# A change to a kernel

A Trainium2 kernel in raw Bass. Each change is traced through the code before it is run; then its result is given, and at the end why.

## The inputs

From the reference program:

~~~python
D_MODEL = 1024
BATCH = 1
SEQ = 1024
DEPTH = 1
DA_HEADS = 4
DA_HEAD_DIM = 64
DA_V_DIM = 2 * DA_HEAD_DIM
DA_QK_WIDTH = DA_HEADS * 2 * DA_HEAD_DIM
DA_WIDTH = DA_HEADS * DA_V_DIM
Q_BLOCK = 128
HB_HEADS = 4
HB_HEAD_DIM = 64
HB_WIDTH = HB_HEADS * HB_HEAD_DIM
MAX_NEG_LOGIT = 80.0
GC_HEADS = 4
GC_KEY_DIM = 32
GC_VAL_DIM = 64
GC_KEY_WIDTH = GC_HEADS * GC_KEY_DIM
GC_WIDTH = GC_HEADS * GC_VAL_DIM
GC_GATE_RANK = 16
GC_GATE_NORMALIZER = 16.0
CHUNK = 64
N_BRANCH = 3
D_FF = 4 * D_MODEL
N_MOD = 6
EPS = 1e-6
IN_SIZES = (DA_QK_WIDTH, DA_QK_WIDTH, DA_WIDTH,
            HB_WIDTH, HB_WIDTH, HB_WIDTH, HB_WIDTH, HB_WIDTH,
            GC_KEY_WIDTH, GC_KEY_WIDTH, GC_WIDTH, GC_WIDTH,
            GC_GATE_RANK, GC_GATE_RANK,
            N_BRANCH * D_MODEL)
D_IN = (2 * DA_QK_WIDTH + DA_WIDTH + 5 * HB_WIDTH + 2 * GC_KEY_WIDTH + 2 * GC_WIDTH
        + 2 * GC_GATE_RANK + N_BRANCH * D_MODEL)
DEPTH_2 = 2
HEAD_DIM = 64
ROPE_THETA = 500000.0
GRID_W = 64
def setup_inputs(seed=0):
    out = dict(first_inputs(seed))
    for name, value in second_inputs(seed + 1).items():
        if name != "x":
            out[name + "_2"] = value
    return out
def setup_inputs(seed=0):
    import zlib
    import numpy as np
    out = dict(_drawn_inputs(seed))
    spreads = {}
    factors = {'diff_subln_g': 4.325,
     'hgrn_norm_g': 4.165,
     'gla_gate_b': 4.848,
     'gla_norm_g': 4.706,
     'norm_mix_2': 2.85,
     'even_gmlp_norm_2': 4.384,
     'even_b_spatial_2': 4.292,
     'odd_cq_norm_2': 8.0,
     'odd_ckv_norm_2': 8.0,
     'odd_dq_norm_2': 8.0,
     'odd_dk_norm_2': 8.0,
     'final_norm_2': 2.837}
    for name, (base, spread) in spreads.items():
        noise = np.random.default_rng([zlib.crc32(name.encode()), seed]).standard_normal(out[name].shape)
        drawn = base * np.exp(spread * noise) if base else spread * noise
        out[name] = __import__('jax').numpy.asarray(drawn.astype(out[name].dtype))
    for name, factor in factors.items():
        out[name] = (out[name] * factor).astype(out[name].dtype)
    return out
~~~

## The kernel

This version passes the check below. Parts that the changes do not touch are left out, as marked.

~~~python
import concourse.bass as bass
from concourse import mybir
from concourse.alu_op_type import AluOpType as ALU
from contextlib import ExitStack
import numpy as np
F32 = mybir.dt.float32
F32R = mybir.dt.float32r
U32 = mybir.dt.uint32
U8 = mybir.dt.uint8
ACT = mybir.ActivationFunctionType
AX = mybir.AxisListType
P = 128
S = 1024
D = 1024
NT = S // P
KD = D // P
HALF = 512
EPS = 1e-6
SLOT = KD * HALF
RING = 4
MLA_W, MLA_AT = 8 * 320, 10
LOWEST = -3.0e38
EVEN_W = KD * 3 * P
LINE = 128
# ... lines 25 to 38 stand in the diff
        return tile
    def ps(self, name, shape):
        return self.ctx.enter_context(self.nc.psum_tensor(f"{self.name}_{name}", shape, F32))
# ... lines 42 to 48 stand in the diff
        self.eng, self.sem, self.n, self.base = eng, sem, 0, 0
    def __call__(self, ins):
        ins.then_inc(self.sem, 1)
        self.n += 1
        self.eng.wait_ge(self.sem, self.base + self.n)
    def turn(self, i, per):
        self.start, self.per, self.base = self.n, per, i * per
    def turned(self, turns):
        assert self.n - self.start == self.per, (self.n - self.start, self.per)
        self.n, self.base = self.start + self.per * turns, 0
class Ring:
    def __init__(self, nc, ctx, w_all):
        self.w, self.total = w_all, w_all.shape[0]
        self.buf, self.buf_r = twin_buffer(nc, ctx, "ring", [P, RING, SLOT])
        self.ready = [ctx.enter_context(nc.semaphore(f"slot_ready{j}")) for j in range(RING)]
        self.free = ctx.enter_context(nc.semaphore("slots_free"))
        self.issued = self.used = self.shift = 0
        self.limit = self.total
    def skip(self, count):
        assert self.issued == self.used
# ... lines 69 to 74 left out
    def wait(self, eng, g, i=0, per=0):
        assert per % RING == 0
# ... lines 77 to 79 left out
    def feed(self, sp, upto=None):
        upto = min(self.used + RING if upto is None else upto, self.limit - self.shift)
        def load(g, row, freed):
            if freed is not None:
                sp.wait_ge(self.free, freed)
            sp.dma_start(self.buf[:, g % RING, :], self.w[row, :, :]).then_inc(self.ready[g % RING], 16)
        while self.issued < upto:
# ... lines 87 to 95 left out
            else:
                load(g, g + self.shift, g - RING + 1 if g >= RING else None)
                self.issued += 1
def fill_up(nc, ctx, name, size):
    if size % LINE:
        ctx.enter_context(nc.sbuf_tensor(f"{name}_fill", [P, LINE - size % LINE], U8))
def twin_buffer(nc, ctx, name, shape):
    with nc.sbuf_tensor(f"{name}_r", shape, F32R) as reduced:
        pass
    return ctx.enter_context(nc.sbuf_tensor(name, shape, F32)), reduced
# ... lines 106 to 108 left out
def three_passes(pe, out, left, right, start, stop):
    (lh, ll), (rh, rl) = left, right
# ... lines 111 to 113 left out
def mod_norm_stage(nc, m):
    with Stage(nc, "mod") as st:
# ... lines 116 to 132 left out
        block = st.block()
# ... lines 134 to 260 left out
def start(eng, *sems):
    for s in sems:
# ... lines 263 to 275 left out
    def __init__(self, st, units, maps, scale, bias=None):
# ... lines 277 to 414 left out
def gemm_stage(nc, m, one, one_low, one_high, keys_by_class, table):
    with Stage(nc, "even_gemm") as st:
        NS, WIDE, NB = 6, 3 * P, 2
        N, SIZE, HEADS = NS * NT, KD * WIDE, 2 * NB
        VW = WIDE - NB * P
        more, more_r = twin_buffer(nc, st.ctx, "even_more", [P, 2, SIZE])
# ... lines 421 to 441 left out
        block = st.block()
        @block.sync
        def _(sp):
            def load(s_):
                sp.dma_start(w_raw[s_ % RING], m["w_even"][s_, :, :]).then_inc(w_in[s_ % RING], 16)
            load(1)
            for t_, src in params:
                sp.dma_start(t_[:], src).then_inc(par_in, 16)
            for s_ in range(2, RING):
                load(s_)
# ... lines 452 to 458 left out
            for n in range(N + 1):
                later = RING + n // NT - 1
                if n % NT == 0 and RING <= later < NS:
                    sp.wait_ge(done, (later - RING + 1) * NT)
                    load(later)
# ... lines 464 to 583 left out
def odd_gemm_stage(nc, m):
    with Stage(nc, "odd_gemm") as st:
        QR, KR, RO = 256, 128, 32
        LOW, WIDE, NB, HEADS, VW = QR + KR + RO, 3 * P + 64, 3, 6, 64
        N = 2 * NT
# ... lines 589 to 633 left out
        block = st.block()
# ... lines 635 to 678 left out
        def _(pe):
# ... lines 680 to 692 left out
            def add_rows(t):
                if t >= 1:
                    pe.wait_ge(added, t)
                for half in range(2):
                    cols = slice(half * HALF, (half + 1) * HALF)
                    for j, y_ in enumerate((y_high, y_low)):
# ... lines 699 to 820 left out
        def _(dve):
# ... lines 822 to 857 left out
            def low_norm(t):
# ... lines 859 to 865 left out
                for j, (of, g) in enumerate(((slice(0, QR), gcq), (slice(QR, QR + KR), gckv))):
# ... lines 867 to 926 left out
QK_W = 3 * S + HALF
def load_grouped(m, sp, qk, pair, sem):
    for what, of in ((0, 16 + 3 * (pair // 2) + pair % 2), (1, 16 + 3 * (pair // 2) + 2)):
        sp.dma_start(qk[:, pair % 2, what * S:(what + 1) * S], m["qkT"][of, :, :]).then_inc(sem, 16)
def mla_gemm_stage(nc, m, slot, qk, qk_low, qk_high):
    with Stage(nc, "mla_gemm") as st:
        G, W, RO = 4, 96, 32
        PAIR_AT, BOTH = 3, slice(0, 2 * S)
        N = 2 * NT
# ... lines 936 to 949 left out
        block = st.block()
        @block.sync
        def _(sp):
            sp.dma_start(cos[:], m["cos_mla"]).then_inc(par_in, 16)
            sp.dma_start(sin[:], m["sin_mla"]).then_inc(par_in, 16)
            load_grouped(m, sp, qk, 0, pair_in)
# ... lines 956 to 997 left out
        def _(act):
            for n in range(N + 1):
# ... lines 1000 to 1015 left out
                if n == PAIR_AT:
                    act.wait_ge(pair_in, 32)
                    act.activation(qk_high[:, 0, BOTH], qk[:, 0, BOTH], ACT.Copy).then_inc(pair_cast, 1)
        @block.vector
        def _(dve):
            step = Steps(dve, stepped)
            dve.wait_ge(par_in, 32)
            for n in range(N):
# ... lines 1024 to 1030 left out
                if n == PAIR_AT + 1:
                    dve.wait_ge(pair_cast, 1)
                    dve.tensor_tensor(qk_low[:, 0, BOTH], qk[:, 0, BOTH], qk_high[:, 0, BOTH].bitcast(F32), ALU.subtract)\
                       .then_inc(pair_split, 1)
            dve.wait_ge(pair_split, 1)
def heads_stage(nc, m, qk, qk_low, qk_high):
    with Stage(nc, "heads") as st:
        GROUPED, PAIRS = 4, 8
        N = PAIRS * NT
# ... lines 1040 to 1058 left out
        LOADS = [0, 2, 2, 2, 6, 6, 6, 6]
# ... lines 1060 to 1066 left out
        block = st.block()
        @block.sync
        def _(sp):
            for p in range(PAIRS):
# ... lines 1071 to 1073 left out
                if latent(p):
                    g, j = divmod(p - GROUPED, 2)
                    for a in range(2):
                        sp.dma_start(qk[:, b, a * S:(a + 1) * S], m["qkT"][5 * g + 2 * a + j, :, :]).then_inc(qk_in[b], 16)
                    for hd in range(2):
                        for half in range(2):
                            r = 64 * hd + 32 * half
                            sp.dma_start(qk[r:r + 32, b, QR], m["qkT"][5 * g + 4, 64 * j + 32 * hd:64 * j + 32 * hd + 32, :])\
                              .then_inc(qk_in[b], 16)
                            if p == GROUPED:
                                sp.dma_start(qk[r:r + 32, 0, KR], m["qkT"][10, 0:32, half * HALF:(half + 1) * HALF])\
                                  .then_inc(kr_in, 16)
                elif p:
                    load_grouped(m, sp, qk, p, qk_in[b])
# ... lines 1088 to 1095 left out
        def _(pe):
            for n in range(-1, N + 1):
                if n + 1 < N:
# ... lines 1099 to 1108 left out
                    for half in range(2):
                        cols = slice(half * HALF, (half + 1) * HALF)
                        for j, (q_, k_) in enumerate(passes):
# ... lines 1112 to 1117 left out
                    if mla:
                        (qh, kh), (ql, kl) = ((t_[:, b, QR][:, toks], t_[:, 0, KR]) for t_ in (qk_high, qk_low))
                        for j, (q_, k_) in enumerate(((qh, kh), (qh, kl), (ql, kh))):
# ... lines 1121 to 1160 left out
        def _(act):
# ... lines 1162 to 1170 left out
            for n in range(-1, N + 1):
                if n >= 0 and n % NT == 5 and n // NT + 1 < PAIRS:
# ... lines 1173 to 1178 left out
                    act.activation(pair_of(qk_high, p), pair_of(qk, p), ACT.Copy).then_inc(high, 1)
# ... lines 1180 to 1201 left out
        def _(dve):
# ... lines 1203 to 1219 left out
            for n in range(-1, N + 1):
                if n >= 0 and n % NT == 6 and n // NT + 1 < PAIRS:
                    p = n // NT + 1
                    dve.wait_ge(high, p)
                    dve.tensor_tensor(pair_of(qk_low, p), pair_of(qk, p), pair_of(qk_high, p).bitcast(F32), ALU.subtract)\
# ... lines 1225 to 1244 left out
def even_stage(nc, m, one, one_low, one_high, k_class, table):
    with Stage(nc, "even") as st:
        PAIRS, NEAR, CLS = 6, 2 * P, 4
        N, SUB, WIN = PAIRS * NT, P // CLS, EVEN_WIN
# ... lines 1249 to 1268 left out
        block = st.block()
# ... lines 1270 to 1297 left out
        def _(pe):
            def scores(n):
# ... lines 1300 to 1314 left out
                for j, (q_, k_) in enumerate(((qh, kh), (qh, kl), (ql, kh))):
# ... lines 1316 to 1328 left out
            def values(w):
# ... lines 1330 to 1336 left out
                for hd, (pt, c) in enumerate(heads):
                    pe.wait_ge((ev_act, ev_dve)[hd], w + 1)
                    for k, t in enumerate(near_tiles(qb)):
                        pe.matmul(O[:, w % 2, c], pt[:, k, :], v_near[:, b, t, c], start=hd == 0 and k == 0, stop=False)
                for hd, (pt, c) in enumerate(heads):
# ... lines 1342 to 1449 left out
def merge_stage(nc, m):
    with Stage(nc, "merge") as st:
        KEEP = 2
# ... lines 1453 to 1463 left out
        block = st.block()
        ROWS = (range(0, 4), range(4, 6), range(6, 8))
        HT, N = NT // 2, 2 * KD
# ... lines 1467 to 1472 left out
        def _(sp):
            for g in range(N):
# ... lines 1475 to 1477 left out
                sp.dma_start(raw[:, g % KEEP, :, :], m["gates"].rearrange("(b c) p s -> p b c s", b=3)
# ... lines 1479 to 1560 left out
def diff_gemm_stage(nc, m, lent, lent_r, first, first_low, first_high, first_table):
    with Stage(nc, "diff_gemm") as st:
        NS, N, KEEP = 5, 3 * NT, 3
        buf, buf_r = m["ring"].buf, m["ring"].buf_r
        h_high = buf_r[:, 2:4, :].rearrange("p a n -> p (a n)").rearrange("p (k s) -> p k s", k=KD)
        more, more_r = twin_buffer(nc, st.ctx, "diff_gemm_more", [P, 2, SLOT])
        raw = [t_[:, b, :] for t_ in (buf, more) for b in range(2)]
        low = [t_[:, b, :] for t_ in (buf_r, more_r) for b in range(2)]
        h_low = m["hT_r"]
        w_high = lent_r
        x = more[:, 1, SLOT // 2:SLOT // 2 + KEEP * HALF].rearrange("p (b n) -> p b n", b=KEEP)
        table_in = st.sem("table_in")
        A = st.ps("acc", [P, 4, HALF])
        ONE = st.sb("ones", [P, 32])
        rows = st.ps("rows", [P, 2, HALF])
        w_cast, w_split, done, x_in = (st.sem(s_) for s_ in ("w_cast", "w_split", "done", "x_in"))
        stepped = st.sem("stepped")
        (zeroed, ones_in, bias_in, part_added, sums_done, rows_done, rows_out, rows_stored) = (
            st.sem(s_) for s_ in ("zeroed", "ones_in", "bias_in", "part_added", "sums_done", "rows_done", "rows_out",
                                  "rows_stored"))
        PARTS, SUMS = 16, m["oN"][:, :, 0:HALF]
        parts = [t_[:, b, SLOT // 2:SLOT].rearrange("p (k n) -> p k n", n=HALF) for t_, b in ((buf, 1), (more, 0))]
        part_in = [st.sem(f"part_in{b}") for b in range(len(parts))]
# ... lines 1584 to 1590 stand in the diff
        def high(s_):
            return w_high[:, s_ % 2, 0:KD * WIDE[s_]]
        def of(slots, s_):
            return slots[s_ % RING][:, 0:KD * WIDE[s_]]
        def kn(ap):
            return ap.rearrange("p (k n) -> p k n", k=KD)
        @block.sync
        def _(sp):
# ... lines 1599 to 1605 stand in the diff
                for s_ in range(RING, NS):
                    if n == LAST[s_ - RING]:
                        sp.wait_ge(done, n)
                        load(s_)
                sp.wait_ge(x_in, n + 1)
                if n < NT:
                    dst = m["v"][n * P:(n + 1) * P, 0:HALF]
                else:
                    what, half = divmod(n - NT, 2)
                    dst = m["qkT"][what, :, half * HALF:(half + 1) * HALF]
                sp.dma_start(dst, x[:, n % KEEP, :]).then_inc(stored[n % KEEP], 16)
                if n == FIRST_IN:
                    for b in range(KEEP):
# ... lines 1619 to 1626 stand in the diff
            pool.memset(SUMS, 0.0).then_inc(zeroed, 1)
            pool.wait_ge(zeroed, 1)
            pool.dma_start(SUMS[0:1, :, :], m["ada_b"][0:1, 2 * D:6 * D].rearrange("o (c n) -> o c n", n=HALF))\
                .then_inc(bias_in, 16)
            for i in range(PARTS):
                if i >= len(parts):
                    pool.wait_ge(part_added, i - len(parts) + 1)
                c, half = divmod(i, 2)
                pool.dma_start(parts[i % len(parts)], m["w_all"][4 + c, :, half * SLOT // 2:(half + 1) * SLOT // 2]
                               .rearrange("p (k n) -> p k n", n=HALF)).then_inc(part_in[i % len(parts)], 16)
            pool.wait_ge(rows_out, 2)
            for c in range(PARTS // 2):
                pool.dma_start(m["mod"][0:1, 2 * D + c * HALF:2 * D + (c + 1) * HALF],
                               parts[0][32 * (c % 4):32 * (c % 4) + 1, c // 4, :]).then_inc(rows_stored, 16)
            pool.wait_ge(rows_stored, 16 * PARTS // 2)
        @block.tensor
        def _(pe):
            for n in range(N):
# ... lines 1645 to 1657 left out
                for k in range(KD):
                    if n < NT:
                        left = [h[:, k, n * P:(n + 1) * P] for h in (h_high, h_low)]
                        right = [v[:, k, :] for v in w]
                    else:
                        j, half = divmod((n - NT) % 4, 2)
                        left = [v[:, k, j * P:(j + 1) * P] for v in w]
                        right = [h[:, k, half * HALF:(half + 1) * HALF] for h in (h_high, h_low)]
                    ins = three_passes(pe, A[:, n % 4, :], left, right, k == 0, k == KD - 1)
                ins.then_inc(done, 1)
        @block.scalar
        def _(act):
# ... lines 1670 to 1674 left out
            for n in range(N):
                act.wait_ge(done, n + 1)
                if n >= KEEP:
                    act.wait_ge(stored[n % KEEP], 16 * (n // KEEP))
# ... lines 1679 to 1716 left out
def diff_stage(nc, m, lent, lent_r, first, first_low, first_high, first_table):
    with Stage(nc, "diff") as st:
        H, N = 4, 4 * NT
        qk, qk_low = ([f_[:, :, :], t_[:, 0, 0:SLOT // 2].rearrange("p (a s) -> p a s", a=2)]
# ... lines 1721 to 1740 left out
        table_in = [st.sem(f"table_in{b}") for b in range(2)]
        block = st.block()
        def own(w):
            return m["oN"][:, w % NT, (w // NT) * P:(w // NT + 1) * P]
        @block.sync
        def _(sp):
            def load(h):
                if h >= 2:
                    sp.wait_ge(scored, 2 * NT * (h - 1))
                if h:
                    sp.dma_start(qk[h % 2], m["qkT"][2 * h:2 * h + 2, :, :].rearrange("a p n -> p a n"))\
                      .then_inc(qk_in[h % 2], 16)
                if h >= 2:
                    sp.wait_ge(shifted, 2 * NT * (h - 1))
                if h:
                    sp.dma_start(table[h % 2], m["alibi"][h, :, :]).then_inc(table_in[h % 2], 16)
# ... lines 1757 to 1762 stand in the diff
            for h in range(2, H):
                load(h)
        @block.tensor
        def _(pe):
            for n in range(-1, N + 2):
                if n + 1 < N:
                    h, qb = divmod(n + 1, NT)
                    b = h % 2
                    if qb == 0 and h:
                        pe.wait_ge(low, h)
                    if n >= 0:
                        pe.wait_ge(shifted, 2 * (n + 1))
                    qh, kh = qk_high[b][:, 0, qb * P:(qb + 1) * P], qk_high[b][:, 1, :]
                    ql, kl = qk_low[b][:, 0, qb * P:(qb + 1) * P], qk_low[b][:, 1, :]
                    passes = ((qh, kh), (qh, kl), (ql, kh))
                    for half in range(2):
                        cols = slice(half * HALF, (half + 1) * HALF)
                        for j, (q_, k_) in enumerate(passes):
# ... lines 1781 to 1807 left out
        def _(act):
# ... lines 1809 to 1820 left out
            for n in range(-1, N + 2):
                if 0 <= n < N and n % NT == 5 and n // NT + 1 < H:
# ... lines 1823 to 1826 left out
                    act.activation(qk_high[h % 2], qk[h % 2], ACT.Copy).then_inc(high, 1)
# ... lines 1828 to 1847 left out
        def _(dve):
# ... lines 1849 to 1857 left out
                dve.wait_ge(root, 1)
                step(dve.tensor_tensor(lam[:, 2:3], lam[:, 1:2], lam[:, 0:1], ALU.subtract))
                step(dve.tensor_scalar(lam[:, 2:3], lam[:, 2:3], -LAM_INIT, None, ALU.add))
                step(dve.tensor_scalar(g_sub[:], g_sub[:], 1.0 - LAM_INIT, None, ALU.mult))
            def mean(h):
                of = ss[:, NT * h:NT * (h + 1)]
                dve.wait_ge(squared, NT * (h + 1))
                dve.tensor_scalar(of, of, 1.0 / P, EPS, ALU.mult, ALU.add).then_inc(root_in, 1)
            def finish(w):
                h, of = w // NT, ss[:, NT * (w // NT):NT * (w // NT + 1)]
                if w % NT == 0:
                    dve.wait_ge(root, h + 2)
                    step(dve.reciprocal(of, of))
                dve.scalar_tensor_tensor(own(w), own(w), ss[:, w:w + 1], g_sub[:], ALU.mult, ALU.mult)
            def shift(u):
                n = u // 2
# ... lines 1874 to 1879 stand in the diff
                c = 896 - P * qb
                dve.memset(wait_taker[:, u % 4:u % 4 + 1], 0.0)
                dve.tensor_tensor_reduce(out=sc[:, u % 4, :],
                                         in0=SA[:, 2 * (u % 2):2 * (u % 2) + 2, :].rearrange("p a n -> p (a n)"),
                                         in1=table[h % 2][:, c:c + S], scale=-0.125, scalar=-LOWEST, op0=ALU.add,
                                         op1=ALU.min, accum_out=nm[:, u % 4:u % 4 + 1]).then_inc(shifted, 1)
            for n in range(-1, N + 2):
                if 0 <= n < N and n % NT == 6 and n // NT + 1 < H:
                    h = n // NT + 1
                    dve.wait_ge(high, h)
                    dve.tensor_tensor(qk_low[h % 2], qk[h % 2], qk_high[h % 2].bitcast(F32), ALU.subtract).then_inc(low, 1)
                if n + 1 < N:
                    shift(2 * n + 2)
                    shift(2 * n + 3)
                if n == -1:
                    make_lambda()
# ... lines 1896 to 1919 left out
def out_norm_stage(nc, m, name, src, gain, gate=None, scale=None, shift=None, turned=range(KD), keep=None, layer=None, ahead=None, o_turned_in=None,
                   halves=False):
    with Stage(nc, name) as st:
        first = m["ring"].take(2)
        o_turned_in = m["hT"] if o_turned_in is None else o_turned_in
        KEEP, mod = 3, scale is not None
# ... lines 1926 to 1940 left out
        stored = [st.sem(f"stored{b}") for b in range(KEEP)] if keep is None else m["x1_stored"][layer]
# ... lines 1942 to 1945 left out
        block = st.block()
# ... lines 1947 to 1951 left out
        def _(sp):
            def load(t):
                if t >= KEEP:
                    sp.wait_ge(stored[t % KEEP], 16 * (t // KEEP))
                    sp.wait_ge(h_ready, t - KEEP + 1)
                sp.dma_start(x[:, t % KEEP, :], src[t * P:(t + 1) * P, :]).then_inc(x_in[t % KEEP], 16)
            load(0)
# ... lines 1959 to 1964 left out
            load(1)
            load(2)
# ... lines 1967 to 1972 left out
            for t in range(NT):
# ... lines 1974 to 1976 left out
                sp.dma_start(m["x1"][t * P:(t + 1) * P, :], x[:, t % KEEP, :]).then_inc(stored[t % KEEP], 16)
# ... lines 1978 to 1980 left out
                if t + KEEP < NT:
                    load(t + KEEP)
            if keep is None:
                for b in range(KEEP):
                    sp.wait_ge(stored[b], 16 * len(range(b, NT, KEEP)))
# ... lines 1986 to 2120 left out
def mlp_load(m, sp, what, turn):
    sp.dma_start(m["ring"].buf[:, what, :], m["w_mlp"][turn, :, :].rearrange("o p n -> (o p) n"))\
      .then_inc(m["mlp_w_in"][what], 16)
def mlp_ahead(m):
    def first_loads(sp):
        for what in range(2):
            mlp_load(m, sp, what, bass.ds(what, 1))
# ... lines 2128 to 2130 left out
def mlp_stage(nc, m):
    with Stage(nc, "mlp") as st:
# ... lines 2133 to 2138 left out
        w_first, w_high = twin_buffer(nc, st.ctx, "mlp_w_high", [P, 2, SLOT])
# ... lines 2140 to 2150 left out
        x_in, w_cast, first_split, w_split, z_done, z_free, r_free, u_in, y_done, y_free, stepped, added, stored = (
            st.sem(s) for s in ("x_in", "w_cast", "first_split", "w_split", "z_done", "z_free", "r_free", "u_in", "y_done",
                                "y_free", "stepped", "added", "stored"))
# ... lines 2154 to 2156 left out
        block = st.block()
# ... lines 2158 to 2172 left out
        def _(pool):
            for t in range(NT):
                pool.wait_ge(x1_ready, t + 1)
                pool.dma_start(m["x1"][t * P:(t + 1) * P, :], x[:, t, :]).then_inc(stored, 16)
            pool.wait_ge(stored, 16 * NT)
# ... lines 2178 to 2340 left out
def spatial_stage(nc, m):
    with Stage(nc, "spatial") as st:
# ... lines 2343 to 2346 left out
        assert slot == 0
# ... lines 2348 to 2358 left out
        block = st.block()
# ... lines 2360 to 2420 left out
def scans_stage(nc, m, lent, lent_r):
    MAX_NEG_LOGIT = 80.0
    with Stage(nc, "scans") as st:
        NC, LEVELS, KEEP = S // P, 8, 3
# ... lines 2425 to 2434 left out
        V12, V12_r = twin_buffer(nc, st.ctx, "scans_V12", [P, NT, 256])
        V = (V0, V12[:, :, 0:P], V12[:, :, P:2 * P])
        stg = st.sb("stg", [P, KEEP, HALF])
        c, c_r = twin_buffer(nc, st.ctx, "scans_c", [P, 2, S])
        E = st.sb("E", [P, 2, S])
        KQ, KQ_r = twin_buffer(nc, st.ctx, "scans_KQ", [P, 2, S])
# ... lines 2441 to 2448 left out
        lbx, lb, om = st.sb("lbx", [P, 4]), st.sb("lb", [P, 4]), st.sb("om", [P, 4])
        w2, b2 = st.sb("w2", [32, 2 * P]), st.sb("b2", [P, 2])
        w2_clear = st.sem("w2_clear")
        A, B, G = st.ps("A", [P, 4, HALF]), st.ps("B", [P, 2, HALF]), st.ps("G", [P, 2, HALF])
        B8 = B[:, :, :].rearrange("p a n -> p (a n)").rearrange("p (c v) -> p c v", v=P)
        def quarter(ps):
            return ps.rearrange("p a n -> p (a n)").rearrange("p (c v) -> p c v", v=256)
        (par_in, t_done, t_in, n_done, n_in, gate_mm, mags, logs, neg_k, keys, spans, spans_e, kend, kt_turned, kn_in,
         kv_done, kv_used, qe_exp, inter_ready, inter_done, inter_used, x_ready, x_exp, kq_ready, lev_done, sel_done,
         intra_done, out_done, root_in, root, stepped, acted, lb_in, q_ready, g_in, g_ready, bg_done,
         bg_out, h_cast, h_split, rank_in, pair_in, first_cast, first_split, w_cast, w_split) = (
            st.sem(x) for x in (
                "par_in", "t_done", "t_in", "n_done", "n_in", "gate_mm", "mags", "logs", "neg_k", "keys", "spans",
                "spans_e", "kend", "kt_turned", "kn_in", "kv_done", "kv_used", "qe_exp", "inter_ready", "inter_done",
                "inter_used", "x_ready", "x_exp", "kq_ready", "lev_done", "sel_done", "intra_done", "out_done",
                "root_in", "root", "stepped", "acted", "lb_in", "q_ready", "g_in", "g_ready", "bg_done",
# ... lines 2465 to 2471 stand in the diff
                  (lbx[:], m["lb_logits"]), (b2[:], m["gate_b"])]
        params += [(w2[16 * d:16 * d + 16, d * P:(d + 1) * P], m["gate_w2"][:, d * P:(d + 1) * P]) for d in range(2)]
        LOADS = (("N", 0, (0,)), ("T", 1, (0, 1)), ("T", 1, (2,)), ("gate", 0, (0, 1)), ("gate", 1, (0, 1)),
                 ("T", 2, (0, 1)), ("T", 2, (2,))) + tuple(("gate", g, (0, 1)) for g in range(2, 12))
# ... lines 2476 to 2481 stand in the diff
                count = NT if what == "N" else 2 * len(cols)
                if j == 0 and b == count - 1:
                    found += [2]
                if j >= 2 and b == at + count // 2 - 1 and j + 1 < len(LOADS):
                    found.append(j + 1)
                at += count
            return found
        def halves_of(high, low, n):
            return [v.rearrange("p (k n) -> p k n", n=n) for v in (high, low)]
        def before(j):
            return max(j - 2, 0) if j != 3 else 0
        turn_raw, turn_low = (t_[:, :, 512:768] for t_ in (m["oN"], m["oN_r"]))
        turn_high = [T_r[:, a, 2, :].rearrange("p (k n) -> p k n", n=2 * P) for a in range(2)]
        def turn_half(t_, a):
            return t_[:, 4 * a:4 * a + 4, :]
        def parts(j):
# ... lines 2498 to 2516 left out
        for tile in TILES:
            total += COST[tile[0]]
            ends.append(total)
# ... lines 2520 to 2523 left out
        def point(u, what, lv=0):
            us = turn_start(u)
            if what == "pro":
                return us + PRO[u]
            if what == "kv":
                return us + PRO[u] + KV[u]
            return us + PRO[u] + KV[u] + (lv + 1) * (MID[u] + LEV[u])
        def last_of(what, u):
            return max(b for b, tile in enumerate(TILES) if tile[0] == what and (what == "N" or tile[1] == u)) + 1
        def last_tile(j):
            return max(b for b, tile in enumerate(TILES) if tile[2] == j) + 1
# ... lines 2535 to 2537 left out
        def _(sp):
# ... lines 2539 to 2553 left out
            def load(j):
                what, x, cols = LOADS[j]
                n = P * len(cols)
                to = turn_raw if j == 1 else region(j)[2].rearrange("p (k n) -> p k n", n=n)
                if j > 1:
                    sp.wait_ge(bg_done, last_tile(before(j)))
                if what == "gate":
                    branch, q = divmod(x, 4)
                    src = slots(14 + branch + 4 * (q // 2), KD, HALF)[:, :, (q % 2) * n:(q % 2 + 1) * n]
                else:
                    src = m["w_hgrn"][x - 1, :, :].rearrange("p (k n) -> p k n", k=KD)[:, :, cols[0] * P:cols[0] * P + n]
                sp.dma_start(to, src).then_inc(turn_in if j == 1 else w_in[(j - 1) % 2], 16)
# ... lines 2566 to 2572 left out
            def store(width, dst):
                sp.dma_start(dst, stg[:, staged % KEEP, 0:width]).then_inc(stored[staged % KEEP], 16)
            for t in range(NT):
                sp.wait_ge(n_in, t + 1)
                store(256, m["gs"][t * P:(t + 1) * P, 0:256])
                staged += 1
            load(1)
            for b, (what, x, j, n) in enumerate(TILES):
                for later in range(2, len(LOADS)):
                    if last_tile(before(later)) == b + 1:
                        load(later)
                if last_tile(len(LOADS) - 2) == b + 1:
                    load_values()
                if what == "T":
                    continue
                sp.wait_ge(bg_out, b + 1)
                if what == "N":
                    store(256, m["gs"][n * P:(n + 1) * P, 256:512])
# ... lines 2591 to 2598 stand in the diff
            def background(us):
                while at[0] < len(TILES) and at[2] < us - 1e-6:
                    b, k = at[0], at[1]
                    what, x, j, n = TILES[b]
                    w = halves_of(FIRST[3][0], FIRST[3][1], HALF) if what == "N" else parts(j)
                    if k == 0:
                        if n == 0:
                            if what == "N":
                                pe.wait_ge(first_split, 4)
                            else:
                                pe.wait_ge(w_split, j)
                        if b >= 2:
                            pe.wait_ge(bg_out, b - 1)
                    if what == "N":
                        left, right = [h[:, k, n * P:(n + 1) * P] for h in (h_high, h_low)], [v[:, k, :] for v in w]
                    else:
                        o, toks = (n // 2) * P, slice((n % 2) * HALF, (n % 2 + 1) * HALF)
                        left, right = w(k, slice(o, o + P)), [h[:, k, toks] for h in (h_high, h_low)]
                    ins = three_passes(pe, G[:, b % 2, :], left, right, k == 0, k == KD - 1)
                    at[2] += COST[what] / KD
# ... lines 2619 to 2715 left out
        def _(act):
            step = Steps(act, acted)
            taken = [0]
            def drain(to):
                while taken[0] < min(to, len(TILES)):
                    b = taken[0]
                    what, x, j, n = TILES[b]
                    act.wait_ge(bg_done, b + 1)
                    if what == "T":
# ... lines 2725 to 2728 left out
                    else:
                        s_ = STAGED.index((what, x, j, n))
                        if what == "N":
                            act.activation(V12[:, n, :], G[:, b % 2, 0:256], ACT.Copy)
                        act.wait_ge(stored[s_ % KEEP], 16 * (s_ // KEEP))
                        width, src = (HALF, G[:, b % 2, :]) if what == "gate" else (256, G[:, b % 2, 256:512])
# ... lines 2735 to 2771 left out
            for t in range(NT):
                act.wait_ge(n_done, t + 1)
                act.activation(V[0][:, t, :], B[:, t % 2, 0:256], ACT.Copy)
                if t >= KEEP:
                    act.wait_ge(stored[t % KEEP], 16 * (t // KEEP))
                act.activation(stg[:, t % KEEP, 0:256], B[:, t % 2, 256:512], ACT.Copy).then_inc(n_in, 1)
            m["ring"].release(act)
            for u in range(3):
# ... lines 2780 to 2832 left out
                for b in range(KEEP):
                    done = [s_ for s_, tile in enumerate(STAGED) if s_ % KEEP == b
                            and tile[0] == ("gla" if gla else "N")]
                    act.wait_ge(stored[b], 16 * (max(done) // KEEP + 1))
# ... lines 2837 to 2846 left out
        def _(dve):
# ... lines 2848 to 2876 left out
            def lower(to):
                while lowered[0] < min(to, len(TILES)):
# ... lines 2879 to 3068 left out
def moe_stage(nc, m, layer, keep_last, out=None):
    with Stage(nc, f"moe{layer}") as st:
# ... lines 3071 to 3082 left out
        gates, rows = st.sb("gates", [P, NE]), st.sb("rows", [P, NE], U32)
# ... lines 3084 to 3086 left out
        sg, a = st.sb("sg", [P, 2, HALF]), st.sb("a", [P, 2, HALF])
        a_high, a_low = st.sb("a_high", [P, 2, K4, P], F32R), st.sb("a_low", [P, 2, K4, P], F32R)
        buf, buf_r = m["ring"].buf, m["ring"].buf_r
        w_high = [m[t_][:, h_ * NT // 2:(h_ + 1) * NT // 2, :].rearrange("p t n -> p (t n)")
                  for t_ in ("oN_r", "hT_r") for h_ in range(2)]
        y = st.sb("y", [P, 2, D])
        taker, zero, zeroed = st.sb("taker", [P, 2 * NE + 1]), st.sb("zero", [P, 1]), st.sem("zeroed")
        TP, AP_ = st.ps("xt_ps", [P, 4, P]), st.ps("at_ps", [P, 4, P])
        G, U, Y = st.ps("g_ps", [P, 2, HALF]), st.ps("u_ps", [P, 2, HALF]), st.ps("y_ps", [P, 2, HALF])
        (wr_ready, logits, lt_in, lt_turned, shifted, exped, aff_in, aff_T, work_in, topped, sel_T, sel_in, stepped,
         xt_done, xt_cast, xt_in, w_cast, w_split, g_done, u_done, gu_free, sg_in, a_in, at_done, at_cast, at_in,
         y_done, y_in,
         added, y_gone) = (
            st.sem(x) for x in (
                "wr_ready", "logits", "lt_in", "lt_turned", "shifted", "exped", "aff_in", "aff_T", "work_in", "topped", "sel_T", "sel_in",
# ... lines 3102 to 3108 stand in the diff
        SLOTS = 3 * EJ
        if keep_last:
            tokens, y_high, y_low, gain = last_rows(m, (first + 3 * NE - 2) % RING)
            token_ids, mark, ids_in = st.sb("token_ids", [P, S]), st.sb("mark", [P, 1]), st.sem("ids_in")
        if out is not None:
            f_gain, f_ss, f_rs = st.sb("f_gain", [P, D]), st.sb("f_ss", [P, NT + 1]), st.sb("f_rs", [P, NT + 1])
            (f_gain_in, last_in, last_added, f_squared, f_mean, f_root, f_normed, f_stored, f_patched) = (
# ... lines 3116 to 3121 stand in the diff
            high, low = w_high[n % RING], buf_r[:, (first + n) % RING, :]
            return [v.rearrange("p (k n) -> p k n", k=k) for v in (high, low)]
        @block.sync
        def _(sp):
            if keep_last:
                sp.dma_start(token_ids[:], m["alibi"][0, 0:1, 896:896 + S].to_broadcast([P, S])).then_inc(ids_in, 16)
            m["ring"].feed(sp)
            if keep_last:
                sp.wait_ge(y_done, 2 * LAST)
                sp.dma_start(gain, m["norm_mix_2_1"]).then_inc(m["gain_in"], 16)
                sp.wait_ge(added, 16 * LAST)
                for t in range(NT):
                    if t % 4 == 0:
                        sp.wait_ge((g_done, u_done)[t // 4], NE)
                    sp.dma_start(m["oN"][:, t, :], m["x1"][t * P:(t + 1) * P, :]).then_inc(m["rows_in"][t], 16)
            if out is not None:
# ... lines 3138 to 3148 left out
        def _(pool):
            for b, s_ in enumerate(m["x1_stored"][layer]):
# ... lines 3151 to 3188 left out
        def _(pe):
# ... lines 3190 to 3221 left out
            def product(i, j, what, done, n):
                pe.wait_ge(w_split, i * SLOTS + n + 1)
                if what is G:
# ... lines 3225 to 3227 left out
                for k in range(KD):
                    ins = three_passes(pe, what[:, j % 2, :], [x_[:, j % 2, k, :] for x_ in (x_high, x_low)],
# ... lines 3230 to 3265 left out
        def _(act):
# ... lines 3267 to 3311 left out
            def body(i, more):
                for j in range(EJ):
# ... lines 3314 to 3330 left out
                    for half in range(2):
# ... lines 3332 to 3339 left out
                        act.activation(y_high[:, cols] if kept else y[:, j % 2, cols], Y[:, half, :], ACT.Copy,
                                       scale=gates[:, bass.ds(EJ * i + j, 1)]).then_inc(y_in, 1)
# ... lines 3342 to 3348 left out
        def _(dve):
# ... lines 3350 to 3394 left out
            dve.tensor_tensor(gates[:], sel[:, 0, :], sel[:, 2, :], ALU.max)
# ... lines 3396 to 3457 left out
            if keep_last:
# ... lines 3459 to 3462 left out
                for half in range(2):
                    cols = slice(half * HALF, (half + 1) * HALF)
                    dve.wait_ge(y_in, 2 * NE + half + 1)
                    dve.scalar_tensor_tensor(y_low[:, cols], Y[:, half, :], gates[:, LAST:NE], y_high[:, cols].bitcast(F32),
                                             ALU.mult, ALU.subtract)
def build_program(nc, m, out):
    with ExitStack() as ctx:
# ... lines 3470 to 3473 left out
        m["gs"] = nc.dram_tensor("gate_rows", (S, HALF), F32, kind="Internal").ap()
        m["gates"] = nc.dram_tensor("branch_gates", (3 * KD, P, S), F32, kind="Internal").ap()
        m["h"] = nc.dram_tensor("h_rows", (S, D), F32, kind="Internal").ap()
        m["ident_dram"], m["ident"] = m["ident"], ctx.enter_context(nc.sbuf_tensor("identity", [P, P], F32))
        m["wr"] = ctx.enter_context(nc.sbuf_tensor("wr", [P, KD, 16], F32))
        m["cact"] = ctx.enter_context(nc.sbuf_tensor("cact", [P, KD], F32))
        ctx.enter_context(nc.sbuf_tensor("to_the_line", [P, BANK - FIRST_BYTE % BANK - 4 * (P + 16 * KD + KD)], U8))
        m["ring"] = Ring(nc, ctx, m["w_all"])
        m["hT"], m["hT_r"] = twin_buffer(nc, ctx, "hT", [P, KD, S])
        m["oN"], m["oN_r"] = twin_buffer(nc, ctx, "oN", [P, NT, D])
        m["ident_in"] = ctx.enter_context(nc.semaphore("ident_in"))
        m["mlp_w_in"] = [ctx.enter_context(nc.semaphore(f"mlp_w_in{j}")) for j in range(2)]
        m["even_in"] = ctx.enter_context(nc.semaphore("even_in"))
        m["v_in"] = ctx.enter_context(nc.semaphore("v_in"))
        m["wr_in"] = ctx.enter_context(nc.semaphore("wr_in"))
        m["x1_stored"] = [[ctx.enter_context(nc.semaphore(f"x1_stored{l}_{b}")) for b in range(3)] for l in range(2)]
# ... lines 3490 to 3495 stand in the diff
        with ExitStack() as both:
            lent, lent_r = twin_buffer(nc, both, "lent", [P, 2, SLOT])
            scans_stage(nc, m, lent, lent_r)
            m["ring"].skip(16)
            m["ring"].limit = BEFORE_MLP
            one, one_low = twin_buffer(nc, both, "diff_first", [P, 2, S])
            one_high = lent_r[:, 0, SLOT // 2:SLOT].rearrange("p (a s) -> p a s", a=2)
            table = lent[:, 1, SLOT // 2:SLOT // 2 + 1920]
            diff_gemm_stage(nc, m, lent, lent_r, one, one_low, one_high, table)
            diff_stage(nc, m, lent, lent_r, one, one_low, one_high, table)
        merge_stage(nc, m)
        out_norm_stage(nc, m, "out", m["x"], m["norm_mlp_g"], gate=2, scale=4, shift=3, turned=(), ahead=mlp_ahead(m),
                       o_turned_in=m["oN"], halves=True)
        m["ring"].limit = BEFORE_MLP + 1
        mlp_stage(nc, m)
        spatial_stage(nc, m)
        with ExitStack() as both:
            one, one_low, one_high = (both.enter_context(nc.sbuf_tensor(f"even_one{n_}", [P, 2, S], dt))
                                      for n_, dt in (("", F32), ("_low", F32R), ("_high", F32R)))
            keys_by_class = [m["oN"][:, 4:8, b * 2 * P:(b + 1) * 2 * P] for b in range(2)]
            table = both.enter_context(nc.sbuf_tensor("even_table", [P, 1088], F32))
            gemm_stage(nc, m, one, one_low, one_high, keys_by_class, table)
            m["ring"].limit = BEFORE_MLP + 1 + 2
            even_stage(nc, m, one, one_low, one_high, keys_by_class, table)
        m["ring"].limit = BEFORE_MLP + 1 + 2 + 48 + 1
        out_norm_stage(nc, m, "out_even", m["x1"], m["norm_ffn_2_0"], turned=range(6, 8), keep=m["h"], layer=0)
        moe_stage(nc, m, 0, keep_last=True)
        slot = odd_gemm_stage(nc, m)
        with ExitStack() as both:
            qk, qk_low = twin_buffer(nc, both, "heads_qk", [P, 2, QK_W])
            qk_high = both.enter_context(nc.sbuf_tensor("heads_qk_high", [P, 2, QK_W], F32R))
            mla_gemm_stage(nc, m, slot, qk, qk_low, qk_high)
            m["ring"].limit = m["ring"].total
# ... lines 3529 to 3534 stand in the diff
    return out
BEFORE_MLP = 12 + 2 + 8 + 2
def weight_slots(a):
    slots = []
    def dense(w):
        for c in range(0, w.shape[1], HALF):
            part = w[:, c:c + HALF]
            slots.append(slot_of(part, KD, part.shape[1]))
    dense(a["ada_w"][0])
    w_in = a["w_in"][0]
    slots.append(slot_of(np.concatenate([w_in[:, 2816:3072], w_in[:, 3584:3616]], 1), KD, 288))
    slots.append(slot_of(w_in[:, 3072:3584], KD, HALF))
    up = np.concatenate([a["w_up_a"][0], a["w_up_b"][0], a["w_up_c"][0]], 0)
    for half in range(2):
        c = half * HALF
        for branch in range(3):
            o = 3616 + branch * D + c
            slots.append(slot_of(w_in[:, o:o + HALF], KD, HALF))
        slots.append(slot_of(up[:, c:c + HALF], KD, HALF))
    dense(a["w_out"][0])
    def experts(layer):
        for e in range(17):
            if e < 16:
                slots.append(slot_of(a["moe_w_gate_2"][layer, e], KD, HALF))
                slots.append(slot_of(a["moe_w_up_2"][layer, e], KD, HALF))
            if e:
                slots.append(slot_of(a["moe_w_down_2"][layer, e - 1], 4, D))
# ... lines 3562 to 3565 left out
    slots.append(slot_of(a["odd_w_in_2"][0][:, 0:416], KD, 416))
# ... lines 3567 to 3582 left out
def constants():
# ... lines 3584 to 3592 left out
    for l in range(1, 8):
        size = 1 << l
        same = idx[:, None] // size == idx[None, :] // size
        masks.append(same & (idx[:, None] // (size // 2) != idx[None, :] // (size // 2)))
# ... lines 3597 to 3608 left out
def layouts(a):
# ... lines 3610 to 3625 left out
    for h in range(4):
# ... lines 3627 to 3629 left out
        pairs.append(k_tiles(np.concatenate([q, k, k, v, v], 1)))
# ... lines 3631 to 3662 left out
~~~

## The check

Each version is built for the chip and then run in the instruction-level simulator with its race detector on. The run must end, and the outputs must be finite and agree with the reference within bounds. A version can fail by a data race, a semaphore race, a deadlock, NaN or inf, wrong values, a read of memory that it has not written, or a refusal by the build. The simulator fills memory that was never written with NaN and refuses most reads of bytes that still belong to an earlier tile.

## Change 1, to the kernel above

~~~diff
--- before.py
+++ after.py
@@ -25,14 +25,14 @@
 BANK = 2048
 FIRST_BYTE = 16512
 class Stage:
+    left = []
     def __init__(self, nc, name):
         self.nc, self.name, self.ctx, self.sems = nc, name, ExitStack(), []
     def __enter__(self):
         return self
     def __exit__(self, *exc):
         self.ctx.__exit__(*exc)
-        self.nc.clear_and_free_semaphores(self.sems)
-        self.nc.all_engine_barrier()
+        Stage.left.append(self.sems)
     def sb(self, name, shape, dt=F32):
         tile = self.ctx.enter_context(self.nc.sbuf_tensor(f"{self.name}_{name}", shape, dt))
         fill_up(self.nc, self.ctx, f"{self.name}_{name}", int(np.prod(shape[1:])) * (1 if dt == U8 else 4))
@@ -42,7 +42,11 @@
     def sem(self, name):
         self.sems.append(self.nc.alloc_semaphore(f"{self.name}_{name}"))
         return self.sems[-1]
+    def clear_left(self):
+        while Stage.left:
+            self.nc.clear_and_free_semaphores(Stage.left.pop())
     def block(self):
+        self.clear_left()
         return self.ctx.enter_context(self.nc.Block())
 class Steps:
     def __init__(self, eng, sem):
@@ -1584,7 +1588,7 @@
         first_in, first_cast, first_split = (st.sem(s_) for s_ in ("first_in", "first_cast", "first_split"))
         FIRST_IN, FIRST_CAST = NT + 6, NT + 8
         w_in = [st.sem(f"w_in{b}") for b in range(RING)]
-        stored = [st.sem(f"stored{b}") for b in range(KEEP)]
+        stored = m["qk_stored"]
         LAST = [NT + 4 * s_ for s_ in range(NS)]
         WIDE = [HALF] + [2 * P] * 4
         block = st.block()
@@ -1599,7 +1603,10 @@
             src = m["w_diff"].rearrange("h p (k n) -> h p k n", k=KD)
             def load(s_):
                 sp.dma_start(kn(of(raw, s_)), src[s_ - 1, :, :, 0:2 * P]).then_inc(w_in[s_ % RING], 16)
-            for s_ in range(1, RING):
+            load(1)
+            for b, sem in enumerate(m["gates_stored"]):
+                sp.wait_ge(sem, 16 * len(range(b, 64, 3)))
+            for s_ in range(2, RING):
                 load(s_)
             sp.dma_start(first_table, m["alibi"][0, :, :]).then_inc(table_in, 16)
             for n in range(N):
@@ -1619,8 +1626,6 @@
                         sp.wait_ge(stored[b], 16 * len(range(b, NT + 4, KEEP)))
                     sp.dma_start(first[:, :, :], m["qkT"][0:2, :, :].rearrange("a p n -> p a n")).then_inc(first_in, 16)
             sp.wait_ge(table_in, 16)
-            for b in range(KEEP):
-                sp.wait_ge(stored[b], 16 * len(range(b, N, KEEP)))
         @block.gpsimd
         def _(pool):
             pool.memset(ONE[:], 1.0).then_inc(ones_in, 1)
@@ -1757,6 +1762,8 @@
             sp.dma_start(lp[:], m["diff_lambda"]).then_inc(par_in, 16)
             sp.dma_start(g_sub[:], m["diff_subln_g"]).then_inc(par_in, 16)
             sp.dma_start(v[:], m["v"][:, 0:HALF].rearrange("(t p) c -> p t c", p=P)).then_inc(v_in, 16)
+            for b, sem in enumerate(m["qk_stored"]):
+                sp.wait_ge(sem, 16 * len(range(b, 3 * NT, 3)))
             load(1)
             for half in range(2):
                 sp.dma_start(m["ring"].buf[:, half, :], m["w_all"][17 + 4 * half, :, :]).then_inc(m["up_in"][half], 16)
@@ -1874,6 +1881,9 @@
                 h, qb = divmod(n, NT)
                 if n % NT == 0 and u % 2 == 0 and h:
                     dve.wait_ge(table_in[h % 2], 16 * ((h + 1) // 2))
+                if u == 2:
+                    for b, sem in enumerate(m["qk_stored"]):
+                        dve.wait_ge(sem, 16 * len(range(b, 3 * NT, 3)))
                 dve.wait_ge(scored, u + 1)
                 if n >= 2:
                     dve.wait_ge(mixed, n - 1)
@@ -2465,7 +2475,7 @@
                 "bg_out", "h_cast", "h_split", "rank_in", "pair_in", "first_cast", "first_split", "w_cast", "w_split"))
         w_in = [st.sem(f"w_in{b}") for b in range(2)]
         turn_in, values_cast = st.sem("turn_in"), st.sem("values_cast")
-        stored = [st.sem(f"stored{b}") for b in range(KEEP)]
+        stored = m["gates_stored"]
         block = st.block()
         params = [(E[:, 0, :], m["levels"]), (E[:, 1, :], m["restart"]), (own[0][:], m["own32"]),
                   (own[1][:], m["own64"]), (gn[0][:], m["gla_norm_g"]), (gn[1][:], m["hgrn_norm_g"]),
@@ -2476,6 +2486,7 @@
         TILES = [(what, x, j, n) for j, (what, x, cols) in enumerate(LOADS)
                  for n in range(NT if what == "N" else 2 * len(cols))]
         STAGED = [("gla", 0, 0, t) for t in range(NT)] + [tile for tile in TILES if tile[0] != "T"]
+        assert len(STAGED) == 64 and KEEP == 3
         def split_after(b):
             at, found = 0, []
             for j, (what, x, cols) in enumerate(LOADS):
@@ -2591,8 +2602,6 @@
                 else:
                     store(HALF, m["gates"][2 * x + n // 2, :, (n % 2) * HALF:(n % 2 + 1) * HALF])
                 staged += 1
-            for b in range(KEEP):
-                sp.wait_ge(stored[b], 16 * len(range(b, len(STAGED), KEEP)))
         @block.tensor
         def _(pe):
             at = [0, 0, 0.0]
@@ -3102,7 +3111,6 @@
                 "stepped", "xt_done", "xt_cast", "xt_in", "w_cast", "w_split", "g_done", "u_done",
                 "gu_free", "sg_in", "a_in", "at_done", "at_cast", "at_in", "y_done", "y_in", "added", "y_gone"))
         xs_in, add_up_in = [st.sem(f"xs_in{b}") for b in range(EJ)], st.sem("add_up_in")
-        block = st.block()
         L = G[:, 0, 0:NT * NE].rearrange("p (t e) -> p t e", e=NE)
         second = slice(32, 32 + NE)
         ids = m["ident"]
@@ -3116,6 +3124,7 @@
                 st.sem(x) for x in ("f_gain_in", "last_in", "last_added", "f_squared", "f_mean", "f_root", "f_normed",
                                     "f_stored", "f_patched"))
             f_in = [st.sem(f"f_in{t}") for t in range(NT)]
+        block = st.block()
         def final_tile(t):
             return m["oN"][:, t, :] if t < NT else xs[:, 0, :]
         def w_views(n, k):
@@ -3490,6 +3499,8 @@
         m["h_kept"] = [[ctx.enter_context(nc.semaphore(f"h_kept{l}_{b}")) for b in range(2)] for l in range(2)]
         m["gain_in"] = ctx.enter_context(nc.semaphore("gain_in"))
         m["rows_in"] = [ctx.enter_context(nc.semaphore(f"rows_in{t}")) for t in range(NT)]
+        m["gates_stored"], m["qk_stored"] = ([ctx.enter_context(nc.semaphore(f"{what}_stored{b}")) for b in range(3)]
+                                             for what in ("gates", "qk"))
         m["up_in"] = [ctx.enter_context(nc.semaphore(f"up_in{j}")) for j in range(2)]
         m["ring"].limit = 4
         mod_norm_stage(nc, m)
@@ -3529,6 +3540,8 @@
             heads_stage(nc, m, qk, qk_low, qk_high)
         out_norm_stage(nc, m, "out_odd", m["x1"], m["norm_ffn_2_1"], turned=(), keep=m["h"], layer=1)
         moe_stage(nc, m, 1, keep_last=False, out=out[0, :, :])
+        Stage(nc, "end").clear_left()
+        nc.all_engine_barrier()
 def slot_of(w, k, n):
     out = np.zeros((P, SLOT), np.float32)
     out[:, :k * n] = w.reshape(k, P, n).transpose(1, 0, 2).reshape(P, k * n)
~~~

### Trace

1. The diff, hunk by hunk.
 - `Stage`: `__exit__` loses `clear_and_free_semaphores` and `all_engine_barrier`. It appends `self.sems` to `Stage.left`, and `block()` clears that list before it opens `nc.Block()`.
 - `diff_gemm`: `stored` becomes `m["qk_stored"]`. Sync waits on `gates_stored` between `load(1)` and `load(2)`. The closing wait on `stored` goes.
 - `diff`: sync waits on `qk_stored` before `load(1)`, and the vector engine waits on it at `u == 2`.
 - `scans`: `stored` becomes `m["gates_stored"]`, a count assertion comes in, and the closing wait goes.
 - `moe`: `st.block()` moves below the last `st.sem`.
 - `build_program`: six long-lived semaphores, and at the end a clear and a barrier.

2. Is a semaphore cleared while its own stage still uses it? Before, the clear came straight after `self.ctx.__exit__`, with the barrier behind it. Whatever made that clear safe (the block's exit or the clear call itself) came before the removed barrier. The clear now has the same position relative to the previous block, so the order "last wait, then clear" stands.

3. Can the next stage meet a semaphore being cleared? Stage N+1 runs its `st.sem` calls before `st.block()`, while stage N's semaphores are not yet freed, so its numbers differ. Stage N+2 can receive N's numbers, but the clear was emitted before block N+1, and the end of N+1 lies between. The hazard is a semaphore allocated after `st.block()`. In `moe` the names `ids_in`, `f_gain_in` to `f_patched` and `f_in` were such, and the moved line now follows all of them. In `diff_gemm`, `diff` and `scans` every printed `st.sem` precedes `block = st.block()`. Lines after the block in `merge` and others are left out and are not judged.

4. Two stages' semaphores are now live together. `scans` has 46 named ones and about five more. `diff_gemm` has roughly 30. The kernel-wide ones printed are about 40. `moe`, with about 55, beside `out_norm` is of the same size. The Trainium skill's overview gives 256 per core, of which some are reserved, so this likely fits.

5. `Stage.left` is a class list. Each `block()` pops it empty, and `Stage(nc, "end").clear_left()` empties it after the last `moe`. The first stage finds nothing to clear. The generator that fills `m["gates_stored"], m["qk_stored"]` yields two lists of three, made before `mod_norm_stage`. Both names exist before use.

6. Count for `gates_stored`. `STAGED` has 8 "gla" tiles, 8 "N" tiles, and 12 gate loads of 2·2 = 4 tiles, or 48. The sum is 64 and the assertion holds. Slots 0, 1, 2 take 22, 21 and 21 stores, so the values reach 352, 336 and 336. Sync in `diff_gemm` waits for `16 * len(range(b, 64, 3))`, the same numbers. Inside `scans` the scalar engine waits `16 * (s_ // KEEP)` before refilling a slot, so one store per semaphore is in flight and no partial counts mix. The `gs` rows are still waited for by the scalar engine's `max(done) // KEEP + 1`.

7. The last gate stores may still be reading `stg` when `diff_gemm` begins. Who writes those bytes? After `lent`, `diff_gemm` holds `diff_first` (2·1024·4 = 8 KiB) at 0 to 8, then `more` (32 KiB) at 8 to 40, then `ONE`. Unwaited writers are: gpsimd into `parts[1]`, the second half of `more[0]`, 16 to 24; the scalar engine into `x`, 32 to 38; and `ONE` at 40. `load(2)` writes 8·256·4 = 8 KiB at 8 to 16, behind the wait.

8. Where is `stg`? The ring takes 64 KiB, `hT` 32, `oN` 32 and `lent` 32, that is 160 KiB, above about 18 KiB of base and constants. At most about 46 KiB of the 224 remains. `scans` prints `V12` 8, `stg` 6, `c` 8, `E` 8 and `KQ` 8, in all 38 KiB, so any tiles before `V12` total less than 8 KiB. With nothing before it, `stg` is at 8 to 14 KiB, inside `load(2)`'s bytes and clear of `parts[1]`, `x` and `ONE`. Up to 2 KiB of small tiles before it changes nothing. Between 2 and 8 KiB it would reach `parts[1]`, which has no wait. Lines 2425 to 2434 are left out, so this is not fully closed, but the place of the new wait fits the first layout.

9. `load(1)` before the wait goes to `buf[:, 1, :]`, a ring slot, which is not `stg`. The DRAM `gates` are read only in `merge`, after sync has passed the wait in `diff_gemm`. This closes.

10. Count for `qk_stored`: N = 24 stores, eight per semaphore, 128 each. Both new waits ask `16 * len(range(b, 3 * NT, 3))` = 128. The scalar engine's reuse wait `16 * (n // KEEP)` is unchanged, and at n = 14 sync asks for 64 each, covering stores 0 to 11.

11. `diff` loads `v[:]` from `m["v"]` before the new wait. Is that DRAM read early? `m["v"]` is written by n = 0 to 7, all covered by the wait at `FIRST_IN` = 14, on the same sync engine. `load(1)` reads `qkT[2:4]`, written by n ≥ 12, and the wait of 128 stands in front. `load(0)` reads no `qkT`. Ordered.

12. The last three stores may still be reading `x` at 32 to 38 KiB. In `diff` the first 8 KiB is again `diff_first`. If `v` (8·512·4 = 16 KiB) takes 8 to 24 and `sc` (four slots of 4 KiB) 24 to 40, `sc` slots 2 and 3 cover 32 to 40. The vector engine first writes slot 2 at `u == 2`, reached at n = 0 after `u` = 0 and 1 at n = -1. The wait is there, before `tensor_tensor_reduce`. The allocation lines are left out, yet the placement matches this map exactly. The other waiters on these semaphores only read them, and nothing clears them in between.

13. Can a new wait deadlock? All stores were issued in the preceding stage and depend on nothing later. The added vector wait hangs on DMAs alone. No cycle.

14. `moe`'s tensors that came after the block are now entered before it, in the same order, so addresses do not move, and the block closes before they are released. The end clear follows the last block and is followed by a barrier.

15. Weighing: counts, DRAM order and semaphore reuse close. The riskiest access is an unwaited write in `diff_gemm` over `stg`. The space sum puts `stg` where `load(2)` writes, behind `sp.wait_ge(sem, 16 * len(range(b, 64, 3)))`. A pass is forecast, with a data race on left-out allocations as the remaining risk.

Verdict before the run: it passes the check (chance of passing: 79 in 100).

### Result

The version passed the check. It also gave the right result on a Trainium2 chip.

## Why change 1 passed

A near version failed with a semaphore race:

~~~text
SemaphoreRace: SP (I-18809) increments semaphore 138:moe0_ids_in from 0 to 16 but is not ordered after Pool (I-18803), which cleared it: on hardware the increment may land before that and be discarded.
~~~

From that version to this one:

~~~diff
--- before.py
+++ after.py
@@ -3112,5 +3112,4 @@
                 "gu_free", "sg_in", "a_in", "at_done", "at_cast", "at_in", "y_done", "y_in", "added", "y_gone"))
         xs_in, add_up_in = [st.sem(f"xs_in{b}") for b in range(EJ)], st.sem("add_up_in")
-        block = st.block()
         L = G[:, 0, 0:NT * NE].rearrange("p (t e) -> p t e", e=NE)
         second = slice(32, 32 + NE)
@@ -3126,4 +3125,5 @@
                                     "f_stored", "f_patched"))
             f_in = [st.sem(f"f_in{t}") for t in range(NT)]
+        block = st.block()
         def final_tile(t):
             return m["oN"][:, t, :] if t < NT else xs[:, 0, :]
~~~

The change drops the barrier after every stage and clears a stage's semaphores inside the next `st.block()`, just before `nc.Block()`. The easiest place to break is a semaphore allocated after that call: it can receive a number that the clear has just freed, and nothing printed then orders the clear before its first increment. `moe` had such semaphores: `ids_in`, the names `f_gain_in` to `f_patched`, and `f_in`. The version under test puts `block = st.block()` after the `f_in` line, so all of them are allocated while the previous stage's numbers are still held.

The near version kept `block = st.block()` right after `add_up_in`. Its message names the pair: SP's increment of `moe0_ids_in` from 0 to 16, the `token_ids` load's `.then_inc(ids_in, 16)`, is not ordered after the Pool instruction that cleared that semaphore. The lines that differ only move the `block` call. The rule, that an increment must be ordered after the clear of its semaphore, comes from the message.

The removed store waits are replaced by waits on kernel-wide semaphores: 352, 336 and 336 for `gates_stored`, and 128 each for `qk_stored`.

The trace in hindsight. The forecast was right. Step 3 decided it: it named the semaphores allocated after the block in `moe` and closed on the moved line, which the near version's message confirms for `ids_in`. Recounted: 8 + 8 + 48 = 64 stores, split 22, 21 and 21; 24 stores at eight per semaphore give 128. Steps 8 and 12 rested on left-out allocations: the places of `stg`, `v` and `sc` were inferred. The pass settles for the simulator that no reported race came from them, and the chip run gave the right result. Step 2 rested on the unprinted body of `clear_and_free_semaphores`, and step 4 on an estimate of the count; the build accepted it. Its "roughly 30" for `diff_gemm` is high: the printed `st.sem` calls make 23, which only widens the room.

To carry over. When the clearing of one stage's semaphores is moved into the next stage's block opening and the barrier is dropped, check that every semaphore of that next stage is allocated before the call that clears and frees.
